# Expert loop start-up: clearing of the gather and output staging tiles, and the semaphores that order it

A Trainium2 kernel in raw Bass, reviewed for correctness before it was run.

## The reference

~~~python
import math
import jax, jax.numpy as jnp
from jax import lax
import numpy as np
D_MODEL = 1024
BATCH = 1
SEQ = 512
DEPTH = 1
CHUNK = 64
N_META = 16
D_CONV = D_MODEL // 4
CONV_WIDTH = 31
N_Q_HEADS = 8
N_KV_HEADS = 2
HEAD_DIM = 64
D_ATTN = N_Q_HEADS * HEAD_DIM
D_KV = N_KV_HEADS * HEAD_DIM
WINDOW = 128
N_PREV_CHUNKS = WINDOW // CHUNK - 1
N_HGRN_HEADS = 4
HGRN_DIM = 64
D_HGRN = N_HGRN_HEADS * HGRN_DIM
D_MIX = D_CONV + D_ATTN + D_HGRN
IN_SPLITS = (2 * D_CONV, D_ATTN, D_KV, D_KV, D_HGRN, D_HGRN, D_HGRN, D_HGRN)
D_IN_PROJ = 2 * D_CONV + D_ATTN + 2 * D_KV + 4 * D_HGRN
N_GROUPS = 4
EXPERTS_PER_GROUP = 8
N_EXPERTS = N_GROUPS * EXPERTS_PER_GROUP
TOP_K = 2
D_EXPERT = D_MODEL // 4
EPS = 1e-6
kernel_name = "hymba_chunked_conv_swa_hgrn2_hmoe"
def _rmsnorm(x, g):
    xf = x.astype(jnp.float32)
    y = xf * lax.rsqrt(jnp.mean(xf * xf, axis=-1, keepdims=True) + EPS)
    return (y * g.astype(jnp.float32)).astype(x.dtype)
def _split_cols(u):
    pts = [int(p) for p in np.cumsum(np.array(IN_SPLITS))[:-1]]
    return jnp.split(u, pts, axis=-1)
def _alibi_slopes(n_heads):
    return jnp.exp2(-8.0 * (jnp.arange(n_heads, dtype=jnp.float32) + 1.0) / n_heads)
def _conformer_conv(u, dw_w, dw_b, ln_g, ln_b):
    a, gate = jnp.split(u, 2, axis=-1)
    h = a * jax.nn.sigmoid(gate)
    h = lax.conv_general_dilated(
        h, dw_w[:, None, :].astype(h.dtype), window_strides=(1,),
        padding=[(CONV_WIDTH - 1, 0)],
        dimension_numbers=('NWC', 'WIO', 'NWC'), feature_group_count=D_CONV)
    hf = (h + dw_b).astype(jnp.float32)
    mu = jnp.mean(hf, axis=-1, keepdims=True)
    var = jnp.mean(jnp.square(hf - mu), axis=-1, keepdims=True)
    hf = (hf - mu) * lax.rsqrt(var + EPS) * ln_g.astype(jnp.float32) + ln_b.astype(jnp.float32)
    return jax.nn.silu(hf).astype(u.dtype)
def _sink_attention(q, k, v, bias, valid, sinks):
    s = jnp.einsum('...ikgd,...jkd->...kgij', q, k).astype(jnp.float32) * (HEAD_DIM ** -0.5)
    s = jnp.where(valid, s + bias, -jnp.inf)
    sink = jnp.broadcast_to(sinks.astype(jnp.float32)[:, :, None, None], s.shape[:-1] + (1,))
    p = jax.nn.softmax(jnp.concatenate([s, sink], axis=-1), axis=-1)[..., :-1]
    return jnp.einsum('...kgij,...jkd->...ikgd', p.astype(v.dtype), v)
def _swa_mixer(q, k, v, sinks):
    B, L, _ = q.shape
    G = N_Q_HEADS // N_KV_HEADS
    q = q.reshape(B, L, N_KV_HEADS, G, HEAD_DIM)
    k = k.reshape(B, L, N_KV_HEADS, HEAD_DIM)
    v = v.reshape(B, L, N_KV_HEADS, HEAD_DIM)
    slopes = _alibi_slopes(N_Q_HEADS).reshape(N_KV_HEADS, G)
    sinks = sinks.reshape(N_KV_HEADS, G)
    qm, km, vm = q[:, :N_META], k[:, :N_META], v[:, :N_META]
    pm = jnp.arange(N_META)
    dist_m = jnp.abs(pm[:, None] - pm[None, :]).astype(jnp.float32)
    out_m = _sink_attention(qm, km, vm, -slopes[:, :, None, None] * dist_m, True, sinks)
    nc = (L - N_META) // CHUNK
    qr = q[:, N_META:].reshape(B, nc, CHUNK, N_KV_HEADS, G, HEAD_DIM)
    kr = k[:, N_META:].reshape(B, nc, CHUNK, N_KV_HEADS, HEAD_DIM)
    vr = v[:, N_META:].reshape(B, nc, CHUNK, N_KV_HEADS, HEAD_DIM)
    def shift(a, p):
        return jnp.pad(a, ((0, 0), (p, 0), (0, 0), (0, 0), (0, 0)))[:, :nc]
    prevs = list(range(N_PREV_CHUNKS, 0, -1))
    kb = jnp.concatenate([jnp.broadcast_to(km[:, None], (B, nc, N_META, N_KV_HEADS, HEAD_DIM))]
                         + [shift(kr, p) for p in prevs] + [kr], axis=2)
    vb = jnp.concatenate([jnp.broadcast_to(vm[:, None], (B, nc, N_META, N_KV_HEADS, HEAD_DIM))]
                         + [shift(vr, p) for p in prevs] + [vr], axis=2)
    c = jnp.arange(nc)[:, None]
    j = jnp.arange(CHUNK)[None, :]
    qpos = N_META + c * CHUNK + j
    kpos = jnp.concatenate([jnp.broadcast_to(pm[None], (nc, N_META))]
                           + [N_META + (c - p) * CHUNK + j for p in prevs] + [qpos], axis=1)
    kvalid = jnp.concatenate([jnp.ones((nc, N_META), bool)]
                             + [jnp.broadcast_to(c >= p, (nc, CHUNK)) for p in prevs]
                             + [jnp.ones((nc, CHUNK), bool)], axis=1)
    dist = jnp.abs(qpos[:, :, None] - kpos[:, None, :]).astype(jnp.float32)
    bias = -slopes[None, :, :, None, None] * dist[:, None, None]
    out_r = _sink_attention(qr, kb, vb, bias, kvalid[:, None, None, None, :], sinks)
    return jnp.concatenate([out_m.reshape(B, N_META, D_ATTN),
                            out_r.reshape(B, nc * CHUNK, D_ATTN)], axis=1)
def _hgrn2_chunk_step(S, inp):
    q, k, v, g = inp
    b = jnp.cumsum(g, axis=2)
    causal = jnp.tril(jnp.ones((CHUNK, CHUNK), bool))[:, :, None]
    decay = jnp.exp(jnp.where(causal, b[:, :, :, None, :] - b[:, :, None, :, :], -jnp.inf))
    A = jnp.einsum('bhtd,bhsd,bhtsd->bhts', q, k, decay)
    o = jnp.einsum('bhtd,bhde->bhte', q * jnp.exp(b), S) + jnp.einsum('bhts,bhse->bhte', A, v)
    b_last = b[:, :, -1:, :]
    S_new = jnp.exp(b_last[:, :, 0])[..., None] * S + jnp.einsum('bhsd,bhse->bhde', k * jnp.exp(b_last - b), v)
    return S_new, o
def _hgrn2_mixer(q, f_logit, i_in, g_out, lb, norm_g):
    B, L, _ = q.shape
    H, dk = N_HGRN_HEADS, HGRN_DIM
    f32 = jnp.float32
    qf = jax.nn.silu(q.astype(f32))
    z = f_logit.astype(f32)
    log_f = jnp.logaddexp(jnp.log(lb), jnp.log1p(-lb) + jax.nn.log_sigmoid(z))
    kf = (1.0 - lb) * jax.nn.sigmoid(-z)
    vf = i_in.astype(f32)
    pad = (-L) % CHUNK
    n = (L + pad) // CHUNK
    def to_chunks(a):
        a = jnp.pad(a, ((0, 0), (pad, 0), (0, 0)))
        return a.reshape(B, n, CHUNK, H, dk).transpose(1, 0, 3, 2, 4)
    S0 = jnp.zeros((B, H, dk, dk), f32)
    _, o = lax.scan(_hgrn2_chunk_step, S0, (to_chunks(qf), to_chunks(kf), to_chunks(vf), to_chunks(log_f)))
    o = o.transpose(1, 0, 3, 2, 4).reshape(B, n * CHUNK, H, dk)[:, pad:]
    o = o * lax.rsqrt(jnp.mean(o * o, axis=-1, keepdims=True) + EPS) * norm_g.astype(f32).reshape(H, dk)
    o = o.reshape(B, L, D_HGRN) * jax.nn.silu(g_out.astype(f32))
    return o.astype(q.dtype)
def _hier_moe(h, w_rg, b_rg, w_re, b_re, w_gate, w_up, w_down):
    B, L, D = h.shape
    f32 = jnp.float32
    x = h.reshape(-1, D)
    N = x.shape[0]
    p_group = jax.nn.softmax((x @ w_rg).astype(f32) + b_rg.astype(f32), axis=-1)
    g_w, g_idx = lax.top_k(p_group, 1)
    e_logits = ((x @ w_re).astype(f32) + b_re.astype(f32)).reshape(N, N_GROUPS, EXPERTS_PER_GROUP)
    e_logits = jnp.take_along_axis(
        e_logits, jnp.broadcast_to(g_idx[:, :, None], (N, 1, EXPERTS_PER_GROUP)), axis=1)[:, 0]
    p_exp = jax.nn.softmax(e_logits, axis=-1)
    e_w, e_idx = lax.top_k(p_exp, TOP_K)
    e_w = e_w / jnp.sum(e_w, axis=-1, keepdims=True)
    comb = jnp.sum(jax.nn.one_hot(e_idx, EXPERTS_PER_GROUP, dtype=f32) * e_w[..., None], axis=1) * g_w
    comb = jax.nn.one_hot(g_idx[:, 0], N_GROUPS, dtype=f32)[:, :, None] * comb[:, None, :]
    wg = w_gate.reshape(N_GROUPS, EXPERTS_PER_GROUP, D, D_EXPERT)
    wu = w_up.reshape(N_GROUPS, EXPERTS_PER_GROUP, D, D_EXPERT)
    wd = w_down.reshape(N_GROUPS, EXPERTS_PER_GROUP, D_EXPERT, D)
    y = jnp.zeros((N, D), f32)
    for grp in range(N_GROUPS):
        act = jax.nn.silu(jnp.einsum('nd,edf->nef', x, wg[grp])) * jnp.einsum('nd,edf->nef', x, wu[grp])
        act = act * comb[:, grp, :, None].astype(act.dtype)
        y = y + jnp.einsum('nef,efd->nd', act, wd[grp]).astype(f32)
    return y.reshape(B, L, D).astype(h.dtype)
def setup_inputs(seed: int = 0) -> dict:
    key = jax.random.key(seed)
    ks = jax.random.split(key, 24)
    def n(k, shape, scale):
        return scale * jax.random.normal(k, shape, jnp.float32)
    return {
        "x": n(ks[0], (BATCH, SEQ, D_MODEL), 1.0),
        "meta_tokens": n(ks[1], (N_META, D_MODEL), 1.0),
        "mix_norm": 1.0 + n(ks[2], (DEPTH, D_MODEL), 0.02),
        "w_in": n(ks[3], (DEPTH, D_MODEL, D_IN_PROJ), D_MODEL ** -0.5),
        "conv_dw_w": n(ks[4], (DEPTH, CONV_WIDTH, D_CONV), CONV_WIDTH ** -0.5),
        "conv_dw_b": n(ks[5], (DEPTH, D_CONV), 0.02),
        "conv_ln_g": 1.0 + n(ks[6], (DEPTH, D_CONV), 0.02),
        "conv_ln_b": n(ks[7], (DEPTH, D_CONV), 0.02),
        "attn_sinks": n(ks[8], (DEPTH, N_Q_HEADS), 0.5),
        "hgrn_lb_logits": n(ks[9], (DEPTH, D_HGRN), 0.5),
        "hgrn_norm_g": 1.0 + n(ks[10], (DEPTH, D_HGRN), 0.02),
        "w_out": n(ks[11], (DEPTH, D_MIX, D_MODEL), D_MIX ** -0.5),
        "ffn_norm": 1.0 + n(ks[12], (DEPTH, D_MODEL), 0.02),
        "w_router_group": n(ks[13], (DEPTH, D_MODEL, N_GROUPS), D_MODEL ** -0.5),
        "b_router_group": n(ks[14], (DEPTH, N_GROUPS), 0.01),
        "w_router_expert": n(ks[15], (DEPTH, D_MODEL, N_EXPERTS), D_MODEL ** -0.5),
        "b_router_expert": n(ks[16], (DEPTH, N_EXPERTS), 0.01),
        "w_exp_gate": n(ks[17], (DEPTH, N_EXPERTS, D_MODEL, D_EXPERT), D_MODEL ** -0.5),
        "w_exp_up": n(ks[18], (DEPTH, N_EXPERTS, D_MODEL, D_EXPERT), D_MODEL ** -0.5),
        "w_exp_down": n(ks[19], (DEPTH, N_EXPERTS, D_EXPERT, D_MODEL), D_EXPERT ** -0.5),
        "final_norm": 1.0 + n(ks[20], (D_MODEL,), 0.02),
    }
def reference(x, meta_tokens, mix_norm, w_in, conv_dw_w, conv_dw_b, conv_ln_g, conv_ln_b,
              attn_sinks, hgrn_lb_logits, hgrn_norm_g, w_out, ffn_norm, w_router_group,
              b_router_group, w_router_expert, b_router_expert, w_exp_gate, w_exp_up,
              w_exp_down, final_norm):
    B = x.shape[0]
    h_res = jnp.concatenate([jnp.broadcast_to(meta_tokens[None].astype(x.dtype), (B, N_META, D_MODEL)), x], axis=1)
    lbs = jnp.cumsum(jax.nn.softmax(hgrn_lb_logits.astype(jnp.float32), axis=0), axis=0)
    lbs = lbs - lbs[0]
    for l in range(DEPTH):
        h = _rmsnorm(h_res, mix_norm[l])
        u = h @ w_in[l]
        u_conv, q_a, k_a, v_a, q_h, f_h, i_h, g_h = _split_cols(u)
        y_conv = _conformer_conv(u_conv, conv_dw_w[l], conv_dw_b[l], conv_ln_g[l], conv_ln_b[l])
        y_attn = _swa_mixer(q_a, k_a, v_a, attn_sinks[l])
        y_hgrn = _hgrn2_mixer(q_h, f_h, i_h, g_h, lbs[l], hgrn_norm_g[l])
        h_res = h_res + jnp.concatenate([y_conv, y_attn, y_hgrn], axis=-1) @ w_out[l]
        h_res = h_res + _hier_moe(_rmsnorm(h_res, ffn_norm[l]), w_router_group[l], b_router_group[l],
                                  w_router_expert[l], b_router_expert[l], w_exp_gate[l],
                                  w_exp_up[l], w_exp_down[l])
    return _rmsnorm(h_res, final_norm)[:, N_META:]
_drawn_inputs = setup_inputs
def setup_inputs(seed=0):
    import zlib
    import numpy as np
    out = dict(_drawn_inputs(seed))
    spreads = {}
    factors = {'conv_ln_g': 9.369,
     'conv_ln_b': 3.949,
     'attn_sinks': 15.319,
     'hgrn_norm_g': 11.845,
     'b_router_group': 11.442,
     'b_router_expert': 12.745,
     'final_norm': 8.67,
     'ffn_norm': 2.673}
    for name, (base, spread) in spreads.items():
        noise = np.random.default_rng([zlib.crc32(name.encode()), seed]).standard_normal(out[name].shape)
        drawn = base * np.exp(spread * noise) if base else spread * noise
        out[name] = __import__('jax').numpy.asarray(drawn.astype(out[name].dtype))
    for name, factor in factors.items():
        out[name] = (out[name] * factor).astype(out[name].dtype)
    return out
~~~

## The kernel before

This version passed the check below.

Parts that the change does not touch are left out, as marked.

~~~python
import numpy as np
import concourse.bass as bass
from concourse import mybir
from contextlib import ExitStack
F32 = mybir.dt.float32
I32 = mybir.dt.int32
U32 = mybir.dt.uint32
ALU = mybir.AluOpType
ACT = mybir.ActivationFunctionType
AX = mybir.AxisListType.X
P = 128
D = 1024
KT = D // P
SEQ = 512
NT = SEQ // P
META = 16
CHUNK = 64
NC_ = SEQ // CHUNK
TAPS = 31
HD = 64
NQ, NKV = 8, 2
NE, NG, EPG = 32, 4, 8
DE = 256
EPS = 1e-6
LEVELS = (32, 16, 8, 4, 2, 1)
BC = 64
NBLK = NE + 2 * SEQ // BC
FAR = 8192
NEG = -1.0e30
C_A, C_GATE, C_Q, C_K, C_V = 0, 256, 512, 1024, 1152
C_HQ, C_HF, C_HI, C_HG = 1280, 1536, 1792, 2048
D_IN = 2304
K_ID = 0
K_TRI = K_ID + P
K_ONE = K_TRI + P
K_MEAN = K_ONE + P
K_HEAD = K_MEAN + P
K_RESET = K_HEAD + P
K_MASK = K_RESET + SEQ
K_DIST = K_MASK + (len(LEVELS) + 1) * CHUNK
DW = CHUNK + META + P
K_IOTA = K_DIST + NT * DW
K_TOK = K_IOTA + 64
K_THR = K_TOK + NT
K_EPS = K_THR + 7
K_ALL = K_EPS + 1
# ... lines 47 to 73 left out
def trunk(nc, x, meta_tokens, mix_norm, w_in, conv_dw_w, conv_dw_b, conv_ln_g, conv_ln_b, attn_sinks,
# ... lines 75 to 77 left out
    with ctx:
        def sb(name, shape, dt=F32):
            return ctx.enter_context(nc.sbuf_tensor(name, shape, dt))
        def sem(name):
            return ctx.enter_context(nc.semaphore(name))
        bank = [ctx.enter_context(nc.psum_tensor(f"bank{i}", [P, 512], F32)) for i in range(8)]
# ... lines 84 to 104 left out
        TT = META + SEQ
# ... lines 106 to 132 left out
        A = cut(area_h, 1024).rearrange("p (c t) -> p c t", c=2)
# ... lines 134 to 161 left out
        kb_ready = sem("kb_ready"); kbT = sem("kbT"); k2_a = sem("k2_a"); k2_v = sem("k2_v")
        u_done = sem("u_done"); state_done = sem("state_done"); g_done = sem("g_done"); g_used = sem("g_used")
        o_done = sem("o_done"); osq_done = sem("osq_done"); ms_done = sem("ms_done"); orstd = sem("orstd"); y_h = sem("y_h")
        conv_done = sem("conv_done"); mean_done = sem("mean_done"); cen_done = sem("cen_done")
        csq = sem("csq"); var_done = sem("var_done"); crstd = sem("crstd"); cnorm = sem("cnorm"); y_c = sem("y_c")
        s_done = sem("s_done"); s_ready = sem("s_ready"); p_exp = sem("p_exp"); p_ready = sem("p_ready")
        pT = sem("pT"); pa_ready = sem("pa_ready"); pb_ready = sem("pb_ready"); pv = sem("pv"); y_a = sem("y_a")
        den = sem("den"); pads = sem("pads")
        EW = KT * DE
        ring = [area_w[:, KT * D:KT * D + 3 * EW], area_w[:, 0:3 * EW], area_g[:, 0:3 * EW], area_g[:, 3 * EW:6 * EW]]
        ring = [ring[0], ring[2], ring[3], ring[1]]
        w_gate = [a[:, 0:EW].rearrange("p (k n) -> p k n", k=KT) for a in ring]
        w_up = [a[:, EW:2 * EW].rearrange("p (k n) -> p k n", k=KT) for a in ring]
        w_down = [a[:, 2 * EW:3 * EW].rearrange("p (f d) -> p f d", f=2) for a in ring]
        JUNK = KT * D + 3 * EW
        xf = area_h[:, 0:NT * D].rearrange("p (j d) -> p j d", j=NT)
        xg = [area_m[0:BC, i * D:(i + 1) * D] for i in range(2)]
        yb = [area_m[0:BC, (2 + i) * D:(3 + i) * D] for i in range(2)]
        xgT = [area_h[:, i * 512:(i + 1) * 512].rearrange("p (k t) -> p k t", k=KT) for i in range(2)]
        sg = [area_h[:, 1024 + i * 128:1152 + i * 128] for i in range(2)]
        aT = [area_h[:, 1280 + i * 128:1408 + i * 128] for i in range(2)]
        ye = [area_h[:, 0:NT * D].rearrange("p (j d) -> p j d", j=NT), area_m[:, :].rearrange("p (j d) -> p j d", j=NT)]
        at[0] = 6 * EW
        NR = NG + NE
        logit = cut(area_g, NT * NR).rearrange("p (j n) -> p j n", j=NT)
        glog, gexp = (cut(area_g, NT * NG).rearrange("p (j n) -> p j n", j=NT) for _ in range(2))
        t4, oh4 = (cut(area_g, NT * NG).rearrange("p (j n) -> p j n", j=NT) for _ in range(2))
        ev, t32, oh1, oh2, both, rank = (cut(area_g, NT * NE).rearrange("p (j n) -> p j n", j=NT) for _ in range(6))
        count, blocks, incl, first = (cut(area_g, NE) for _ in range(4))
        over = cut(area_g, NE * 7).rearrange("p (e m) -> p e m", e=NE)
        over4 = cut(area_g, NT * 7).rearrange("p (j m) -> p j m", j=NT)
        gm, gi, m1, i1, m2, i2, gsum, w1, w2, wd, qk, tokf, tokf2 = (cut(area_g, NT) for _ in range(13))
        rk, bk, ck = ([cut(area_g, NT) for _ in range(2)] for _ in range(3))
        slot_is = cut(area_g, 2 * NT * BC).rearrange("p (k j c) -> p k j c", k=2, j=NT)
        block_is = cut(area_g, 2 * NT * 2 * NBLK).rearrange("p (k j w b) -> p k j w b", k=2, j=NT, w=2)
        idx = cut(area_g, 2 * NBLK + 1 + 7).bitcast(I32)
        TW = NE + 2
        tab = cut(area_g, 3 * TW).bitcast(I32)
        ig = [cut(area_g, 1).bitcast(I32) for _ in range(2)]
        isc = [cut(area_g, 1).bitcast(I32) for _ in range(2)]
        assert at[0] <= 16924
        oproj = sem("oproj"); h2_done = sem("h2_done"); fstat = sem("fstat"); xf_ready = sem("xf_ready")
        d_norm = sem("d_norm"); xfT = sem("xfT"); hfT_a = sem("hfT_a"); hfT_v = sem("hfT_v"); d_rt = sem("d_rt"); d_gain = sem("d_gain")
        logits = sem("logits"); gdiff = sem("gdiff"); gprob = sem("gprob"); ediff = sem("ediff"); eprob = sem("eprob")
        picks = sem("picks"); ranks = sem("ranks"); match = sem("match"); slots = sem("slots"); routed = sem("routed")
        d_ring = [sem(f"d_ring{i}") for i in range(4)]
        d_xg = [sem(f"d_xg{i}") for i in range(2)]; d_sc = [sem(f"d_sc{i}") for i in range(2)]
        xgT_made = [sem(f"xgT_made{i}") for i in range(2)]; xgT_ready = [sem(f"xgT_ready{i}") for i in range(2)]
        gu_done = [sem(f"gu_done{i}") for i in range(2)]; sg_ready = [sem(f"sg_ready{i}") for i in range(2)]
        act_ready = [sem(f"act_ready{i}") for i in range(2)]; down_done = [sem(f"down_done{i}") for i in range(2)]
        y_half = [sem(f"y_half{i}") for i in range(2)]; y_rest = [sem(f"y_rest{i}") for i in range(2)]
        zeroed = sem("zeroed"); i_step = sem("i_step")
        d_ye = [sem(f"d_ye{j}") for j in range(NT)]; summed = sem("summed"); ostat = sem("ostat"); o_ready = sem("o_ready"); d_out = sem("d_out")
        passed = sem("passed")
        def expert_counts(eng, g, r):
            nb = eng.value_load(tab[0:1, bass.ds(g * 4 + r, 1)], min_val=1, max_val=SEQ // BC)
            own = eng.value_load(tab[0:1, bass.ds(g * 4 + (TW + r), 1)], min_val=0, max_val=NBLK)
            return nb, own
        PROD = (["gate0", "gate1", "a0", "a1", "hq0", "hq1", "hg0", "hg1", "hf0", "hf1", "k",
                 "v0", "v1", "v2", "v3", "vm", "q0", "q1", "q2", "q3"])
        WITH_META = ["gate0", "gate1", "a0", "a1", "hf0", "hf1", "k"]
        COL = {"gate0": C_GATE, "gate1": C_GATE + P, "a0": C_A, "a1": C_A + P, "hq0": C_HQ, "hq1": C_HQ + P,
               "hg0": C_HG, "hg1": C_HG + P, "hf0": C_HF, "hf1": C_HF + P, "k": C_K,
               "q0": C_Q, "q1": C_Q + P, "q2": C_Q + 2 * P, "q3": C_Q + 3 * P}
        LOADS = [(C_GATE, 256), (C_A, 256), (C_HQ, 256), (C_HG, 256), (C_HF, 256), (C_K, 256), (C_HI, 256), (C_Q, 512)]
        LOAD_OF = {"gate": 0, "a": 1, "hq": 2, "hg": 3, "hf": 4, "k": 5, "v": 6, "q": 7}
        EVAC = [n for n in PROD if n not in ("a0", "a1")]
        def made(n):
            return PROD.index(n) + 1
        def taken(n):
            return EVAC.index(n) + 1
        def pbank(n):
            return bank[PROD.index(n) % 4]
        def mcols(n):
            return bank[4 + WITH_META.index(n) % 2][:, 0:META]
        block = ctx.enter_context(nc.Block())
        @block.sync
        def _(sp):
            sp.dma_start(meta_x[:, :], meta_tokens).then_inc(d_meta, 16)
            for j in range(NT):
                sp.dma_start(xs[:, j, :], x[0, j * P:(j + 1) * P, :]).then_inc(d_x[j], 16)
            w_v = w_in[0].rearrange("(k p) n -> p k n", p=P)
            for i, (c0, n) in enumerate(LOADS):
                sp.dma_start(w_in_sb[:, :, c0:c0 + n], w_v[:, :, c0:c0 + n]).then_inc(d_win[i], 16)
            sp.wait_ge(product, len(PROD))
            wo_v = w_out[0].rearrange("(k p) n -> p k n", p=P)
            for i in range(2):
                sp.dma_start(w_out_sb[:, :, i * 512:(i + 1) * 512], wo_v[:, :, i * 512:(i + 1) * 512]).then_inc(d_wout[i], 16)
            sp.wait_ge(g_done, 14)
            sp.dma_start(xs, x[0].rearrange("(j p) d -> p j d", p=P)).then_inc(d_resid, 16)
            def load_expert(e, r):
                d = d_ring[r]
                sp.dma_start(w_gate[r], e(w_exp_gate).rearrange("(k p) n -> p k n", p=P)).then_inc(d, 16)
                sp.dma_start(w_up[r], e(w_exp_up).rearrange("(k p) n -> p k n", p=P)).then_inc(d, 16)
                sp.dma_start(w_down[r], e(w_exp_down).rearrange("(f p) n -> p f n", p=P)).then_inc(d, 16)
            load_expert(lambda w: w[0, 0], 0)
            sp.wait_ge(y_c, 2)
            sp.wait_ge(y_a, 2 * NT)
            for r in (1, 2):
                load_expert(lambda w: w[0, r], r)
            sp.wait_ge(oproj, 2 * NT)
            load_expert(lambda w: w[0, 3], 3)
            for j in range(NT):
# ... lines 265 to 286 left out
        def _(act):
# ... lines 288 to 394 left out
            for ti in range(2):
                step(nc.scalar.activation(ed[1][:, ti, :], bank[2 + ti][:, :], ACT.Ln, bias=eps))
                nc.scalar.activation(ed[1][:, ti, :], ed[1][:, ti, :], ACT.Exp, scale=-0.5).then_inc(orstd, 1)
            def probs(u):
                act.wait_ge(s_ready, u + 1)
                i = u % 2
                for h in range(4):
                    lo = HD if u < 2 else 0
                    nc.scalar.activation(sc[i][:, h, lo:], sc[i][:, h, lo:], ACT.Exp, bias=mx[i][:, h:h + 1],
                                         accum_out=rs[i][:, h:h + 1]).then_inc(a_step, 1); an[0] += 1
                nc.scalar.activation(es[i], es[i], ACT.Exp).then_inc(p_exp, 1)
            def tile_a(u):
                act.wait_ge(pT, u + 1)
                if u >= 1:
                    act.wait_ge(pv, u)
                lo = META if u < 2 else HD + META
                nc.scalar.activation(pa[0:lo, :], bank[5][0:lo, :], ACT.Copy).then_inc(pa_ready, 1)
            def heads_out(u):
                act.wait_ge(pv, u + 1)
                p, g = u // 2, u % 2
                src = bank[7 - 3 * (u % 2)][:, 0:256].rearrange("p (i t) -> p i t", i=2)
                nc.scalar.activation(mixT[:, 2 + 2 * g:4 + 2 * g, p * P:(p + 1) * P], src, ACT.Copy).then_inc(y_a, 1)
            act.wait_ge(y_h, 2)
            act.wait_ge(cnorm, 2)
            U = 2 * NT
            probs(0)
            for u in range(U):
                if u + 1 < U:
                    probs(u + 1)
                tile_a(u)
                heads_out(u)
            for i in range(2):
                nc.scalar.activation(mixT[:, i, :], mixT[:, i, :], ACT.Silu, scale=cols[:, 72 + i:73 + i],
                                     bias=cols[:, 74 + i:75 + i]).then_inc(y_c, 1)
            act.preload_act_table_set("natural_log_exp_and_others")
            for j in range(NT):
                act.wait_ge(h2_done, 2 * j + 2)
                if j == 0:
                    act.wait_ge(oproj, 2 * NT)
                step(nc.scalar.activation(area_w[:, JUNK:JUNK + D], xs[:, j, :], ACT.Square, accum_out=ss[:, j:j + 1]))
                step(nc.scalar.activation(rstd[:, j:j + 1], ss[:, j:j + 1], ACT.Ln, bias=eps, scale=1.0 / D))
                nc.scalar.activation(rstd[:, j:j + 1], rstd[:, j:j + 1], ACT.Exp, scale=-0.5).then_inc(fstat, 1)
            for j in range(NT):
                act.wait_ge(xfT, j + 1)
                src = bank[2 * j + 1][:, :].rearrange("p (k t) -> p k t", k=4)
                nc.scalar.activation(mixT[:, 4:8, j * P:(j + 1) * P], src, ACT.Copy).then_inc(hfT_a, 1)
            act.wait_ge(gdiff, 1)
            nc.scalar.activation(gexp, gexp, ACT.Exp).then_inc(gprob, 1)
            act.wait_ge(ediff, 1)
            nc.scalar.activation(wd, wd, ACT.Exp).then_inc(eprob, 1)
            act.wait_ge(routed, 1)
            act.wait_ge(zeroed, 4)
            def block_act(u, n):
                act.wait_ge(gu_done[u], n + 1)
                nc.scalar.activation(sg[u], bank[2 + u][:, 0:2 * BC], ACT.Silu).then_inc(sg_ready[u], 1)
                act.wait_ge(down_done[u], n + 1)
                act.wait_ge(d_sc[u], n * 16 + 16)
                nc.scalar.activation(yb[u][:, 0:512], bank[4 + 2 * u][0:BC, :], ACT.Copy).then_inc(y_half[u], 1)
            with act.Fori(0, NE // 4) as g:
                for r in range(4):
                    nb, own = expert_counts(act, g, r)
                    block_act(r % 2, own)
                    with act.If(nb > 1):
                        with act.Fori(1, nb) as i:
                            block_act(r % 2, own + i)
            act.preload_act_table_set("natural_log_exp_and_others")
            for j in range(NT):
                act.wait_ge(summed, j + 1)
                step(nc.scalar.activation(area_w[:, JUNK:JUNK + D], xs[:, j, :], ACT.Square, accum_out=ss[:, j:j + 1]))
                step(nc.scalar.activation(rstd[:, j:j + 1], ss[:, j:j + 1], ACT.Ln, bias=eps, scale=1.0 / D))
                nc.scalar.activation(rstd[:, j:j + 1], rstd[:, j:j + 1], ACT.Exp, scale=-0.5).then_inc(ostat, 1)
        @block.vector
        def _(dve):
            vn = [0]
            def step(ins):
                vn[0] += 1
                ins.then_inc(v_step, 1)
                dve.wait_ge(v_step, vn[0])
            def mark(ins):
                vn[0] += 1
                ins.then_inc(v_step, 1)
                return vn[0]
            V = nc.vector
            mark(V.memset(glu[:, :, 0:TAPS - 1], 0.0))
            V.memset(vp[:, :, :], 0.0).then_inc(pads, 1)
            dve.wait_ge(par_T, 1)
            V.tensor_copy(cols[:, :], bank[6][:, 0:78]).then_inc(cols_ready, 1)
            dve.wait_ge(cols_ready, 1)
            for n, j in enumerate([4, 0, 1, 2, 3]):
                dve.wait_ge(rstd_ready, n + 1)
                if j == 4:
                    V.tensor_scalar(meta_x[:, :], meta_x[:, :], rstd[0:META, 4:5], None, ALU.mult).then_inc(xn_ready, 1)
                else:
                    V.tensor_scalar(xs[:, j, :], xs[:, j, :], rstd[:, j:j + 1], None, ALU.mult).then_inc(xn_ready, 1)
                if j == 0:
                    dve.wait_ge(metaT, 1)
                    V.tensor_tensor(hT[:, :, 0:META], bank[7][:, 0:P].rearrange("p (k t) -> p k t", k=KT),
                                    cols[:, 62:70].unsqueeze(2).to_broadcast([P, KT, META]), ALU.mult).then_inc(hT_v, 1)
            dve.wait_ge(xT_done, NT)
            for k in range(0, KT, 2):
                V.tensor_scalar(hT[:, k, META:], bank[k][:, :], cols[:, 62 + k:63 + k], None, ALU.mult).then_inc(hT_v, 1)
            dve.wait_ge(evac, taken("gate1"))
            for i in range(2):
# ... lines 498 to 642 left out
            U = 2 * NT
# ... lines 644 to 689 left out
            V.tensor_tensor(both, oh1, oh2, ALU.add).then_inc(picks, 1)
            dve.wait_ge(gprob, 1)
            step(V.tensor_reduce(gsum, gexp, AX, ALU.add))
            dve.wait_ge(eprob, 1)
            step(V.tensor_scalar(w1, wd, 1.0, None, ALU.add))
            step(V.tensor_tensor(w1, w1, gsum, ALU.mult))
            step(V.reciprocal(w1, w1))
            step(V.tensor_tensor(w2, w1, wd, ALU.mult))
            dve.wait_ge(ranks, 1)
            mark(V.tensor_copy(rank, bank[1][:, 0:NT * NE].rearrange("p (j e) -> p j e", j=NT)))
            step(V.tensor_copy(count, bank[1][:, NT * NE:NT * NE + NE]))
            thr = cst[:, K_THR:K_THR + 7]
            step(V.tensor_tensor(over, count.unsqueeze(2).to_broadcast([P, NE, 7]),
                                 thr.unsqueeze(1).to_broadcast([P, NE, 7]), ALU.is_gt))
            step(V.tensor_reduce(blocks, over, AX, ALU.add))
            step(V.tensor_scalar(blocks, blocks, 1.0, None, ALU.add))
            ones = cst[:, K_ONE:K_ONE + NE]
            step(V.tensor_tensor_scan(incl, ones, blocks, 0.0, ALU.mult, ALU.add))
            step(V.tensor_tensor(first, incl, blocks, ALU.subtract))
            mark(V.tensor_copy(tab[0:1, 0:NE], blocks[0:1, :]))
            mark(V.memset(tab[0:1, 2 * TW:2 * TW + 1], 0))
            step(V.tensor_copy(tab[0:1, 2 * TW + 1:2 * TW + 1 + NE], incl[0:1, :]))
            for u in range(2):
                step(V.tensor_tensor_scan(incl[:, u::2], ones[:, 0:NE // 2], blocks[:, u::2], 0.0, ALU.mult, ALU.add))
            mark(V.memset(tab[0:1, TW:TW + 2], 0))
            mark(V.tensor_copy(tab[0:1, TW + 2:TW + 2 + NE], incl[0:1, :]))
            for k, oh in ((0, oh1), (1, oh2)):
                step(V.tensor_tensor(t32, oh, rank, ALU.mult))
                step(V.tensor_reduce(rk[k], t32, AX, ALU.add))
                step(V.tensor_tensor(t32, oh, first.unsqueeze(1).to_broadcast([P, NT, NE]), ALU.mult))
                step(V.tensor_reduce(bk[k], t32, AX, ALU.add))
                step(V.tensor_tensor(over4, rk[k].unsqueeze(2).to_broadcast([P, NT, 7]),
                                     thr.unsqueeze(1).to_broadcast([P, NT, 7]), ALU.is_ge))
                step(V.tensor_reduce(qk, over4, AX, ALU.add))
                mark(V.tensor_tensor(bk[k], bk[k], qk, ALU.add))
                step(V.scalar_tensor_tensor(out=ck[k], in0=qk, scalar=-float(BC), in1=rk[k], op0=ALU.mult, op1=ALU.add))
            step(V.tensor_scalar(tokf, cst[:, K_TOK:K_TOK + NT], -float(FAR), None, ALU.add))
            step(V.tensor_scalar(tokf2, tokf, float(SEQ), None, ALU.add))
            for k in range(2):
                for j in range(NT):
                    mark(V.tensor_scalar(slot_is[:, k, j, :], cst[:, K_IOTA:K_IOTA + BC], ck[k][:, j:j + 1], None, ALU.is_equal))
                    for w, v in ((0, tokf), (1, tokf2 if k else tokf)):
                        ins = V.tensor_scalar(block_is[:, k, j, w, :], cst[:, K_IOTA:K_IOTA + NBLK], bk[k][:, j:j + 1],
                                              v[:, j:j + 1], ALU.is_equal, ALU.mult)
                        mark(ins)
            dve.wait_ge(v_step, vn[0])
            V.memset(idx[0:BC, NBLK:NBLK + 1], FAR).then_inc(match, 1)
            dve.wait_ge(slots, 1)
            mark(V.tensor_scalar(idx[0:BC, 0:NBLK], bank[2][0:BC, 0:NBLK], float(FAR), None, ALU.add))
            mark(V.tensor_scalar(idx[0:BC, NBLK + 1:2 * NBLK + 1], bank[2][0:BC, NBLK:2 * NBLK], float(FAR), None, ALU.add))
            dve.wait_ge(v_step, vn[0])
            dve.wait_ge(zeroed, 4)
            V.memset(count[0:1, 0:1], 0.0).then_inc(routed, 1)
            def block_dve(u, n):
                dve.wait_ge(xgT_made[u], n + 1)
                V.tensor_copy(xgT[u], bank[u][:, :].rearrange("p (k t) -> p k t", k=KT)).then_inc(xgT_ready[u], 1)
                dve.wait_ge(sg_ready[u], n + 1)
                V.tensor_tensor(aT[u], sg[u], bank[2 + u][:, 2 * BC:4 * BC], ALU.mult).then_inc(act_ready[u], 1)
                dve.wait_ge(down_done[u], n + 1)
                dve.wait_ge(d_sc[u], n * 16 + 16)
                V.tensor_copy(yb[u][:, 512:], bank[5 + 2 * u][0:BC, :]).then_inc(y_rest[u], 1)
            with dve.Fori(0, NE // 4) as g:
                for r in range(4):
                    nb, own = expert_counts(dve, g, r)
                    block_dve(r % 2, own)
                    with dve.If(nb > 1):
                        with dve.Fori(1, nb) as i:
                            block_dve(r % 2, own + i)
            for j in range(NT):
                dve.wait_ge(d_ye[j], 32)
                step(V.scalar_tensor_tensor(out=xs[:, j, :], in0=ye[0][:, j, :], scalar=w1[:, j:j + 1], in1=xs[:, j, :],
                                            op0=ALU.mult, op1=ALU.add))
                V.scalar_tensor_tensor(out=xs[:, j, :], in0=ye[1][:, j, :], scalar=w2[:, j:j + 1], in1=xs[:, j, :],
                                       op0=ALU.mult, op1=ALU.add).then_inc(summed, 1)
            for j in range(NT):
                dve.wait_ge(ostat, j + 1)
                V.scalar_tensor_tensor(out=xs[:, j, :], in0=xs[:, j, :], scalar=rstd[:, j:j + 1], in1=gain_out,
                                       op0=ALU.mult, op1=ALU.mult).then_inc(o_ready, 1)
        @block.tensor
        def _(pe):
            T = nc.tensor
            pe.wait_ge(d_cst, 16)
            pe.wait_ge(d_par, 96)
            T.transpose(bank[6][:, 0:78], rows[:, :], ident[0:78, 0:78]).then_inc(par_T, 1)
            pe.wait_ge(xn_ready, 1)
            for k in range(KT):
                ins = T.transpose(bank[7][:, k * META:(k + 1) * META], meta_x[:, k * P:(k + 1) * P], ident[0:META, 0:META])
            ins.then_inc(metaT, 1)
            for j in range(NT):
                pe.wait_ge(xn_ready, j + 2)
                if j == 0:
                    pe.wait_ge(cols_ready, 1)
                    pe.wait_ge(hT_v, 1)
                for k in range(KT):
                    ins = T.transpose(bank[k][:, j * P:(j + 1) * P], xs[:, j, k * P:(k + 1) * P], ident)
                ins.then_inc(xT_done, 1)
            pe.wait_ge(hT_v, 5)
            pe.wait_ge(hT_a, 4)
            def freed(n):
                i = PROD.index(n) - 4
                old = [PROD[i]] if i >= 0 else []
                if n in WITH_META and WITH_META.index(n) >= 2:
                    old.append(WITH_META[WITH_META.index(n) - 2])
                for o in old:
                    if o[0] == "a":
                        pe.wait_ge(glu_done, int(o[1]) + 1)
# ... lines 796 to 921 left out
            U = 2 * NT
# ... lines 923 to 933 left out
                for n in range(2):
                    for k in range(KT):
                        ins = T.matmul(bank[2 * j + n][:, :], mixT[:, k, j * P:(j + 1) * P], w_out_sb[:, k, n * 512:(n + 1) * 512],
                                       start=(k == 0), stop=(k == KT - 1))
                    ins.then_inc(oproj, 1)
            for j in range(NT):
                pe.wait_ge(xf_ready, j + 1)
                for k in range(KT):
                    ins = T.transpose(bank[2 * j + k // 4][:, (k % 4) * P:(k % 4 + 1) * P], xf[:, j, k * P:(k + 1) * P], ident)
                ins.then_inc(xfT, 1)
            pe.wait_ge(d_rt, 64)
            for j in range(NT):
                pe.wait_ge(hfT_a, j + 1)
                pe.wait_ge(hfT_v, j + 1)
                for k in range(KT):
                    ins = T.matmul(bank[0][:, j * NR:(j + 1) * NR], mixT[:, k, j * P:(j + 1) * P], wr[:, k, :],
                                   start=(k == 0), stop=(k == KT - 1))
                ins.then_inc(logits, 1)
            pe.wait_ge(picks, 1)
            tri, ones = cst[:, K_TRI:K_TRI + P], cst[:, K_ONE:K_ONE + P]
            for j in range(NT + 1):
                o = bank[1][:, j * NE:(j + 1) * NE]
                for i in range(j):
                    ins = T.matmul(o, ones, both[:, i, :], start=(i == 0), stop=(i == j - 1 and j == NT))
                if j < NT:
                    T.matmul(o, tri, both[:, j, :], start=(j == 0), stop=True)
            ins.then_inc(ranks, 1)
            pe.wait_ge(match, 1)
            for k in range(2):
                for j in range(NT):
                    ins = T.matmul(bank[2][0:BC, 0:2 * NBLK], slot_is[:, k, j, :],
                                   block_is[:, k, j, :, :].rearrange("p w b -> p (w b)"),
                                   start=(k == j == 0), stop=(k == 1 and j == NT - 1))
            ins.then_inc(slots, 1)
            pe.wait_ge(routed, 1)
            def block_pe(r, n):
                u = r % 2
                pe.wait_ge(d_xg[u], n * 16 + 16)
                pe.sem_inc(passed, 1)
                for k in range(KT):
                    ins = T.transpose(bank[u][:, k * BC:(k + 1) * BC], xg[u][:, k * P:(k + 1) * P], ident[0:BC, 0:BC])
                ins.then_inc(xgT_made[u], 1)
                pe.wait_ge(xgT_ready[u], n + 1)
                for w, m in ((0, w_gate[r]), (1, w_up[r])):
                    for f in range(2):
                        c = (2 * w + f) * BC
                        for k in range(KT):
                            ins = T.matmul(bank[2 + u][:, c:c + BC], m[:, k, f * P:(f + 1) * P], xgT[u][:, k, :],
                                           start=(k == 0), stop=(k == KT - 1))
                ins.then_inc(gu_done[u], 1)
                pe.wait_ge(act_ready[u], n + 1)
                pe.wait_ge(y_half[u], n)
                pe.wait_ge(y_rest[u], n)
                for h in range(2):
                    for f in range(2):
                        ins = T.matmul(bank[4 + 2 * u + h][0:BC, :], aT[u][:, f * BC:(f + 1) * BC],
                                       w_down[r][:, f, h * 512:(h + 1) * 512], start=(f == 0), stop=(f == 1))
                ins.then_inc(down_done[u], 1)
            with pe.Fori(0, NE // 4) as g:
                for r in range(4):
                    nb, own = expert_counts(pe, g, r)
                    pe.wait_ge(d_ring[r], g * 48 + 48)
                    block_pe(r, own)
                    with pe.If(nb > 1):
                        with pe.Fori(1, nb) as i:
                            block_pe(r, own + i)
        @block.gpsimd
        def _(pool):
            Q = nc.gpsimd
            Q.dma_start(wr[:, :, 0:NG], w_router_group[0].rearrange("(k p) n -> p k n", p=P)).then_inc(d_rt, 16)
            Q.dma_start(wr[:, :, NG:], w_router_expert[0].rearrange("(k p) n -> p k n", p=P)).then_inc(d_rt, 16)
            Q.dma_start(rbias[:, 0:NG], b_router_group[0:1, :].to_broadcast([P, NG])).then_inc(d_rt, 16)
            Q.dma_start(rbias[:, NG:], b_router_expert[0:1, :].to_broadcast([P, NE])).then_inc(d_rt, 16)
            Q.dma_start(gain, ffn_norm[0:1, :].to_broadcast([P, D])).then_inc(d_gain, 16)
            Q.dma_start(gain_out, final_norm.rearrange("(a d) -> a d", a=1).to_broadcast([P, D])).then_inc(d_gain, 32)
            pool.wait_ge(logits, NT)
            for i in range(2):
                Q.memset(xg[i], 0.0).then_inc(zeroed, 1)
                Q.memset(yb[i], 0.0).then_inc(zeroed, 1)
            pool.wait_ge(routed, 1)
            pool.wait_ge(d_norm, 16 * NT)
            def gather(u, n, column, used):
                pool.wait_ge(xgT_made[u], n)
                pool.sem_inc(passed, 1)
                Q.tensor_copy(ig[u][0:BC, :], idx[0:BC, column]).then_inc(i_step, 1)
                pool.wait_ge(i_step, used)
                pool.sem_inc(passed, 1)
                Q.indirect_dma_start(xg[u], None, normed, bass.IndirectOffsetOnAxis(ap=ig[u][0:BC, :].bitcast(U32), axis=0),
                                     bounds_check=SEQ - 1, oob_is_err=False).then_inc(d_xg[u], 16)
            def scatter(u, n, column, used):
                pool.wait_ge(y_half[u], n)
                pool.wait_ge(y_rest[u], n)
                pool.sem_inc(passed, 1)
                Q.tensor_copy(isc[u][0:BC, :], idx[0:BC, column]).then_inc(i_step, 1)
                pool.wait_ge(i_step, used)
                pool.sem_inc(passed, 1)
                Q.indirect_dma_start(expert_out, bass.IndirectOffsetOnAxis(ap=isc[u][0:BC, :].bitcast(U32), axis=0), yb[u], None,
                                     bounds_check=2 * SEQ - 1, oob_is_err=False).then_inc(d_sc[u], 16)
            NONE, TO = NBLK, NBLK + 1
            scatter(0, 0, slice(NONE, NONE + 1), 1)
            with pool.Fori(0, NE // 4) as g:
                for r in range(4):
                    u = r % 2
                    nb, own = expert_counts(pool, g, r)
                    other = pool.value_load(tab[0:1, bass.ds(g * 4 + (TW + r + 1), 1)], min_val=0, max_val=NBLK)
                    base = pool.value_load(tab[0:1, bass.ds(g * 4 + (2 * TW + r), 1)], min_val=0, max_val=NBLK - 1)
                    gather(u, own, bass.ds(base, 1), base * 2 + 2)
                    scatter(1 - u, other, bass.ds(base + NONE, 1), base * 2 + 3)
                    with pool.If(nb > 1):
                        with pool.Fori(1, nb) as i:
                            at_b = base + i
                            gather(u, own + i, bass.ds(at_b, 1), at_b * 2 + 2)
                            scatter(u, own + i, bass.ds(at_b + NONE, 1), at_b * 2 + 3)
            last = pool.value_load(tab[0:1, TW + NE + 1:TW + NE + 2], min_val=16, max_val=NBLK)
            total = pool.value_load(tab[0:1, 2 * TW + NE:2 * TW + NE + 1], min_val=NE, max_val=NBLK)
            scatter(1, last, bass.ds(total + NONE, 1), total * 2 + 2)
_INS = ["x", "meta_tokens", "mix_norm", "w_in", "conv_dw_w", "conv_dw_b", "conv_ln_g", "conv_ln_b", "attn_sinks",
        "hgrn_norm_g", "w_out", "ffn_norm", "w_router_group", "b_router_group", "w_router_expert",
        "b_router_expert", "w_exp_gate", "w_exp_up", "w_exp_down", "final_norm"]
def kernel(**inputs):
    import numpy as _np
    import concourse.bacc as _bacc
    from concourse import mybir as _mybir
    from concourse.bass_utils import run_bass_kernel_spmd as _run
    nc = _bacc.Bacc("TRN2", target_bir_lowering=False, num_devices=1)
    arrays, args = {}, []
    for name in _INS:
        a = _np.ascontiguousarray(inputs[name])
        arrays[f"in_{name}"] = a
        args.append(nc.dram_tensor(f"in_{name}", a.shape, _mybir.dt.from_np(a.dtype), kind="ExternalInput").ap())
    arrays["in_table"] = shape_constants()
    args.append(nc.dram_tensor("in_table", arrays["in_table"].shape, F32, kind="ExternalInput").ap())
    normed = nc.dram_tensor("normed", (SEQ, D), F32, kind="Internal").ap()
    expert_out = nc.dram_tensor("expert_out", (2 * SEQ, D), F32, kind="Internal").ap()
    out = nc.dram_tensor("out_0", (1, SEQ, D), F32, kind="ExternalOutput").ap()
    trunk(nc, *args, normed, expert_out, out)
    r = _run(nc, [arrays], core_ids=[0])
    return r.results[0]["out_0"]
~~~

## The change

The kernel clears the two gather tiles `xg` and the two output staging tiles `yb` before the dynamic expert loop. The change drops the separate `zeroed` semaphore and lets each clear count as a first turn on the handshake that already guards its buffer: `xgT_made`, `y_half` and `y_rest`. Every wait on those three rises by one to match. ACT and DVE then need no start-up wait of their own, and one semaphore is freed.

~~~diff
--- before.py
+++ after.py
@@ -209,9 +209,9 @@
         xgT_made = [sem(f"xgT_made{i}") for i in range(2)]; xgT_ready = [sem(f"xgT_ready{i}") for i in range(2)]
         gu_done = [sem(f"gu_done{i}") for i in range(2)]; sg_ready = [sem(f"sg_ready{i}") for i in range(2)]
         act_ready = [sem(f"act_ready{i}") for i in range(2)]; down_done = [sem(f"down_done{i}") for i in range(2)]
         y_half = [sem(f"y_half{i}") for i in range(2)]; y_rest = [sem(f"y_rest{i}") for i in range(2)]
-        zeroed = sem("zeroed"); i_step = sem("i_step")
+        i_step = sem("i_step")
         d_ye = [sem(f"d_ye{j}") for j in range(NT)]; summed = sem("summed"); ostat = sem("ostat"); o_ready = sem("o_ready"); d_out = sem("d_out")
         passed = sem("passed")
         def expert_counts(eng, g, r):
             nb = eng.value_load(tab[0:1, bass.ds(g * 4 + r, 1)], min_val=1, max_val=SEQ // BC)
@@ -442,9 +442,8 @@
             nc.scalar.activation(gexp, gexp, ACT.Exp).then_inc(gprob, 1)
             act.wait_ge(ediff, 1)
             nc.scalar.activation(wd, wd, ACT.Exp).then_inc(eprob, 1)
             act.wait_ge(routed, 1)
-            act.wait_ge(zeroed, 4)
             def block_act(u, n):
                 act.wait_ge(gu_done[u], n + 1)
                 nc.scalar.activation(sg[u], bank[2 + u][:, 0:2 * BC], ACT.Silu).then_inc(sg_ready[u], 1)
                 act.wait_ge(down_done[u], n + 1)
@@ -737,12 +736,11 @@
             dve.wait_ge(slots, 1)
             mark(V.tensor_scalar(idx[0:BC, 0:NBLK], bank[2][0:BC, 0:NBLK], float(FAR), None, ALU.add))
             mark(V.tensor_scalar(idx[0:BC, NBLK + 1:2 * NBLK + 1], bank[2][0:BC, NBLK:2 * NBLK], float(FAR), None, ALU.add))
             dve.wait_ge(v_step, vn[0])
-            dve.wait_ge(zeroed, 4)
             V.memset(count[0:1, 0:1], 0.0).then_inc(routed, 1)
             def block_dve(u, n):
-                dve.wait_ge(xgT_made[u], n + 1)
+                dve.wait_ge(xgT_made[u], n + 2)
                 V.tensor_copy(xgT[u], bank[u][:, :].rearrange("p (k t) -> p k t", k=KT)).then_inc(xgT_ready[u], 1)
                 dve.wait_ge(sg_ready[u], n + 1)
                 V.tensor_tensor(aT[u], sg[u], bank[2 + u][:, 2 * BC:4 * BC], ALU.mult).then_inc(act_ready[u], 1)
                 dve.wait_ge(down_done[u], n + 1)
@@ -981,10 +979,10 @@
                             ins = T.matmul(bank[2 + u][:, c:c + BC], m[:, k, f * P:(f + 1) * P], xgT[u][:, k, :],
                                            start=(k == 0), stop=(k == KT - 1))
                 ins.then_inc(gu_done[u], 1)
                 pe.wait_ge(act_ready[u], n + 1)
-                pe.wait_ge(y_half[u], n)
-                pe.wait_ge(y_rest[u], n)
+                pe.wait_ge(y_half[u], n + 1)
+                pe.wait_ge(y_rest[u], n + 1)
                 for h in range(2):
                     for f in range(2):
                         ins = T.matmul(bank[4 + 2 * u + h][0:BC, :], aT[u][:, f * BC:(f + 1) * BC],
                                        w_down[r][:, f, h * 512:(h + 1) * 512], start=(f == 0), stop=(f == 1))
@@ -1007,23 +1005,24 @@
             Q.dma_start(gain, ffn_norm[0:1, :].to_broadcast([P, D])).then_inc(d_gain, 16)
             Q.dma_start(gain_out, final_norm.rearrange("(a d) -> a d", a=1).to_broadcast([P, D])).then_inc(d_gain, 32)
             pool.wait_ge(logits, NT)
             for i in range(2):
-                Q.memset(xg[i], 0.0).then_inc(zeroed, 1)
-                Q.memset(yb[i], 0.0).then_inc(zeroed, 1)
+                Q.memset(xg[i], 0.0).then_inc(xgT_made[i], 1)
+                Q.memset(yb[i][:, 0:512], 0.0).then_inc(y_half[i], 1)
+                Q.memset(yb[i][:, 512:], 0.0).then_inc(y_rest[i], 1)
             pool.wait_ge(routed, 1)
             pool.wait_ge(d_norm, 16 * NT)
             def gather(u, n, column, used):
-                pool.wait_ge(xgT_made[u], n)
+                pool.wait_ge(xgT_made[u], n + 1)
                 pool.sem_inc(passed, 1)
                 Q.tensor_copy(ig[u][0:BC, :], idx[0:BC, column]).then_inc(i_step, 1)
                 pool.wait_ge(i_step, used)
                 pool.sem_inc(passed, 1)
                 Q.indirect_dma_start(xg[u], None, normed, bass.IndirectOffsetOnAxis(ap=ig[u][0:BC, :].bitcast(U32), axis=0),
                                      bounds_check=SEQ - 1, oob_is_err=False).then_inc(d_xg[u], 16)
             def scatter(u, n, column, used):
-                pool.wait_ge(y_half[u], n)
-                pool.wait_ge(y_rest[u], n)
+                pool.wait_ge(y_half[u], n + 1)
+                pool.wait_ge(y_rest[u], n + 1)
                 pool.sem_inc(passed, 1)
                 Q.tensor_copy(isc[u][0:BC, :], idx[0:BC, column]).then_inc(i_step, 1)
                 pool.wait_ge(i_step, used)
                 pool.sem_inc(passed, 1)
~~~

## The check

The check is the build for the chip, then a run in the instruction-level simulator with its race detector on. The run must end, and the outputs must be finite and agree with the reference within bounds. The ways it can end:

A. it passes
B. a data race: two accesses to the same memory (SBUF, PSUM or DRAM) that nothing orders, a PSUM bank conflict among them
C. a semaphore race: a wait that different increments can meet, or an increment or clear that is not ordered with a wait and can change what the wait sees
D. deadlock or hang: instructions wait on each other for ever, whether the build finds the cycle, the simulator stops, or the run times out
E. NaN or inf turns up in an output or on the way
F. wrong values: finite, but they differ from the reference by more than the check allows
G. a read of memory that was never written or still holds another tile's data, or an access out of bounds
H. the build refuses the kernel: no space, an operand or instruction that the hardware rules do not allow, or a check of the builder such as low-precision accumulation
I. the chip stops the program with an error

## The review, before the run

**Riskiest point: three semaphores now have two incrementing engines.** `xgT_made[u]` is raised by Pool's memset and by PE, `y_half[u]` by Pool and ACT, `y_rest[u]` by Pool and DVE. A wait could be met by the wrong increment unless the clear always comes first.

- `xgT_made[u]`: PE's first increment follows `pe.wait_ge(d_xg[u], n * 16 + 16)`. That needs gather 0, which Pool issues only after `pool.wait_ge(xgT_made[u], n + 1)`, value 1. Only the memset can supply that 1.
- `y_half[u]`, `y_rest[u]`: ACT and DVE increment after `down_done[u] >= 1`. PE raises that after `pe.wait_ge(y_half[u], n + 1)` and `pe.wait_ge(y_rest[u], n + 1)`. At n = 0 only the clears can meet these.

**Counts for block n of parity u.**
- Gather n waits for n + 1: one clear plus n transposes, so `xg[u]` has been read n times.
- DVE waits for n + 2: one clear plus n + 1 transposes. PE cannot run ahead to the next increment, because block n still needs `xgT_ready[u] >= n + 1` from DVE.
- PE's down projection waits for n + 1: the clear plus n evacuations of banks 4+2u and 5+2u.
- Scatter n waits for n + 1: the clear plus n evacuations. ACT and DVE evacuate block n only after `d_sc[u] >= 16n + 16`, i.e. after scatters 0..n, so the next increment is ordered behind the wait.

All shown waits on the three names moved together: one in `block_dve`, two in `block_pe`, one in `gather`, two in `scatter`.

**Start-up, no deadlock.** `scatter(0, 0, ...)` now waits for 1 on both halves, supplied by the two split memsets. In the first trip `scatter(1, 0)` likewise needs only the clears. Gather 0 feeds PE, `xgT_made[0]` reaches 2, DVE proceeds, PE finds both halves at 1, and ACT and DVE find `d_sc[0]` at 16. The final `scatter(1, last, ...)` needs last + 1, which is reached.

**Orderings that `zeroed` used to give.**
- `yb` clear before the ACT and DVE writes: through PE's two waits and `down_done`.
- `yb` clear before the scatter DMA read: Pool waits on both halves directly.
- `xg` clear before the gather DMA write: Pool's wait for at least 1. In the first gather of each parity, out-of-bounds rows leave zeros, and PE reads them only after `d_xg`.
- Clears against the `mixT` reads in the same area: `pool.wait_ge(logits, NT)` is unchanged.
- Final loads into `ye[1]`, which shares `area_m`: the scatters wait for the clears on both halves, so `d_sc` carries the ordering.
- `routed` no longer implies the clears, and no shown reader still needs it to.

**Shapes and coverage.** `[:, 0:512]` and `[:, 512:]` together cover the old `yb[i]` memset, and the consumers use the same slices. The wait expressions add a constant to a register already in use. One semaphore fewer is requested.

**DVE before its loop.** `dve.wait_ge(v_step, vn[0])` remains before the `routed` memset, so the `tab` and `idx` writes are waited for before `value_load` and Pool's copies. ACT now goes from the `routed` wait straight into `Fori`, as PE already did.

**Numerics.** No arithmetic changes.

**Least trust:** the mixed-producer semaphores under the race detector. By the chains above, no two increments from different engines are unordered. A smaller doubt is a use of these names in the omitted SP lines, whose job is weight reloads and final loads and gives little reason to wait on them.

Chances: A 83%, B 4%, C 6%, D 3%, E 0.5%, F 1%, G 0.5%, H 1.5%, I 0.5%.

Forecast: A

## The result

The version passed the check.

## Which parts matter

Each of these was run through the same check:

- the change without its part at lines 985 to 986 (from `pe.wait_ge(y_half[u], n)`) of the kernel before: passed the check
- the change without its part at lines 1016 to 1025 (from `pool.wait_ge(xgT_made[u], n)`) of the kernel before: failed with a data race ("RaceCondition: Single-core race (core 0) / WRITE(area_g) without proper synchronization with prior op READ(area_g) that updates d_sc0 to 16, but this WRITE only waited on d_sc0 >= 0. / Prior Instruction I-3667 :  PL DMACopy out=[dt.float32@expert_out_set:[[1024, 1024], [1, 1024]]] in=[dt.float32@area_m_set+2048:[[4096, 64], [1, 1024]], dt.uint32@area_g_set+15208:[[19264, 64], [1, 1]], R[Pool_val_1023_3665]] queue=qPoolDynamic mode=Copy oob_is_err=False cce_op=AluOpType.bypass single_packet=False ant_dge_precooked=False  update:S[d_sc0]+=16")

## Why

The change holds because each clear is the first increment its semaphore can receive, and every shown wait on the three semaphores rises by one.

**Scatter and gather waits.** One run decides that this part is needed. Without lines 1016 to 1025, the scatter keeps its old wait of n. The second scatter of parity 0 has n = 1 whatever expert 0's block count is: with one block it is `scatter(1 - u, other, ...)` in the next step, and with more it is `scatter(u, own + i, ...)` at i = 1. A wait for 1 is met by the clear alone, so Pool may rewrite `isc[0]` while the first scatter's DMA still reads it.

The tool message fits. The prior operation is a Pool DMACopy into `expert_out` that reads `area_g` indices and "updates d_sc0 to 16", and the later write "only waited on d_sc0 >= 0". The later write is not printed. That it is `Q.tensor_copy(isc[u][0:BC, :], idx[0:BC, column])` is read from the code.

In the full change the same scatter waits for 2, which is the clear plus one evacuation. ACT and DVE evacuate block 0 only after `act.wait_ge(d_sc[u], n * 16 + 16)` and DVE's equal wait. The first scatter has therefore finished with both `yb[0]` and `isc[0]`.

The gather has the same shape. A wait for n + 1 means n transposes, and PE's nth transpose follows `d_xg[u]` reaching 16n, so the old `ig[u]` and `xg[u]` are free. The left-out part covers gather and scatter together and the message names only the scatter side, so the gather half by itself was not run.

**DVE wait on the transposes.** `dve.wait_ge(xgT_made[u], n + 2)` is the clear plus n + 1 transposes. Left at n + 1, block 0 would be released by the clear, and DVE could copy `bank[u]` before PE had filled it. This was not run.

**PE waits before the down projection.** The version without lines 985 to 986 passed, so the raised PE waits are not what keeps the check green. The code shows two other orderings:

- PE also waits for `act_ready[u]` at n + 1. DVE's multiply for block n stands behind its own evacuation of block n - 1 in DVE's queue. It also waits for ACT's Silu of block n, which stands behind ACT's evacuation of block n - 1. Banks 4+2u and 5+2u are therefore free already.
- At n = 0 the clear of `yb[u]` is ordered before the ACT and DVE writes through `d_sc[u]`, because `scatter(u, 0)` waits for 1 on both halves before it issues.

The raised waits still state the intended count directly. Left at n, the wait would ask for one evacuation fewer than its bank needs.

**Mixed producers.** PE cannot raise `xgT_made[u]` before gather 0, which waits for the clear. ACT and DVE cannot raise their halves before scatter 0, which also waits for the clear. The passing run reports no semaphore race.

**Not settled.** No run removes the DVE wait alone, or separates gather from scatter. The omitted lines could in principle mention these semaphores, but the passing run gives no sign of a stale count.

## On a chip

No chip run is shown. The inner loop counts are loaded from `tab`, so a pass covers only the routings that the check's inputs produced. That a clear's increment means the whole tile is cleared rests on the Trainium skill's "GPSIMD Engine Reference", by which an instruction completes only when all eight cores are done.

## The review in hindsight

The forecast of A was right. What decided it was showing that each mixed semaphore has only one possible first producer ("Only the memset can supply that 1") and then counting every wait as the clear plus the turns it needs (n, or n + 1 for DVE's wait).

There is one real gap. The review never named the index tiles `ig[u]` and `isc[u]`, yet the run without the gather and scatter part failed on an `area_g` read by a scatter, which fits `isc[0]`. Its line on scatter n and `d_sc[u]` contains the chain that protects this tile, but the buffer itself was not listed.

It also gave "through PE's two waits and `down_done`" as the ordering between the `yb` clear and the evacuations. That chain holds in the full change, but it is not the only one: the version with PE's old waits passed, and `d_sc[u]` carries the same ordering.

## What to carry to other kernels

When an initial clear is turned into the first count of an existing handshake, every wait on that semaphore must be recounted. A wait left one short can be met by the clear and let the next turn start while the first is still in flight, as the run with the old gather and scatter waits showed. List every buffer the wait protects, small index tiles included. A wait whose old value still passes may be covered by another chain, so trace that chain before calling the wait either needed or spare.
